# A change to a kernel

A Trainium2 kernel in raw Bass. Each change is traced through the code before it is run; then its result is given, and at the end why.

## The inputs

From the reference program:

~~~python
D_MODEL = 2048
BATCH = 1
SEQ = 256
DEPTH = 1
GRID_W = 64
NA_HEADS = 8
NA_HEAD_DIM = 128
NA_WIDTH = NA_HEADS * NA_HEAD_DIM
NA_MAX_ROWS = 8
NA_COLS = 16
S5_GROUP = 16
S5_GROUPS = 64
S5_WIDTH = S5_GROUP * S5_GROUPS
S5_STATE = 64
D_FF = 256 * (-(-8 * D_MODEL // (3 * 256)))
IN_COLS = 3 * NA_WIDTH + S5_WIDTH + 2 * D_MODEL
LN_EPS = 1e-5
DEEPNORM_ALPHA = (2.0 * DEPTH) ** 0.25
DEEPNORM_BETA = (8.0 * DEPTH) ** -0.25
kernel_name = "hybrid_natten_s5_gated_deepnorm"
_drawn_inputs = setup_inputs
def setup_inputs(seed: int = 0) -> dict:
    key = jax.random.key(seed)
    ks = jax.random.split(key, 32)
    f32 = jnp.float32
    L = DEPTH
    nrm = lambda k, shape, sc: jax.random.normal(k, shape, f32) * sc
    n = jnp.arange(S5_STATE, dtype=f32)
    return {
        "x": nrm(ks[0], (BATCH, SEQ, D_MODEL), 1.0),
        "w_in": nrm(ks[1], (L, D_MODEL, IN_COLS), D_MODEL ** -0.5),
        "b_gate": nrm(ks[2], (L, 2 * D_MODEL), 0.02),
        "na_rpb": nrm(ks[3], (L, NA_HEADS, 2 * NA_MAX_ROWS - 1, 2 * NA_COLS - 1), 0.1),
        "w_na_out": nrm(ks[4], (L, NA_WIDTH, D_MODEL), NA_WIDTH ** -0.5),
        "s5_a_re": -0.5 + nrm(ks[5], (L, 2, S5_GROUPS, S5_STATE), 0.01),
        "s5_a_im": math.pi * n + nrm(ks[6], (L, 2, S5_GROUPS, S5_STATE), 0.01),
        "s5_log_dt": jax.random.uniform(ks[7], (L, 2, S5_GROUPS), f32, math.log(1e-3), math.log(1e-1)),
        "s5_b_re": nrm(ks[8], (L, 2, S5_GROUPS, S5_STATE, S5_GROUP), (2 * S5_GROUP) ** -0.5),
        "s5_b_im": nrm(ks[9], (L, 2, S5_GROUPS, S5_STATE, S5_GROUP), (2 * S5_GROUP) ** -0.5),
        "s5_c_re": nrm(ks[10], (L, 2, S5_GROUPS, S5_GROUP, S5_STATE), (2 * S5_STATE) ** -0.5),
        "s5_c_im": nrm(ks[11], (L, 2, S5_GROUPS, S5_GROUP, S5_STATE), (2 * S5_STATE) ** -0.5),
        "s5_d": nrm(ks[12], (L, S5_GROUPS, S5_GROUP), 1.0),
        "w_glu": nrm(ks[13], (L, S5_WIDTH, S5_WIDTH), S5_WIDTH ** -0.5),
        "b_glu": nrm(ks[14], (L, S5_WIDTH), 0.02),
        "w_s5_out": nrm(ks[15], (L, S5_WIDTH, D_MODEL), S5_WIDTH ** -0.5),
        "w_out": nrm(ks[16], (L, D_MODEL, D_MODEL), DEEPNORM_BETA * D_MODEL ** -0.5),
        "ln1_g": 1.0 + nrm(ks[17], (L, D_MODEL), 0.02),
        "ln1_b": nrm(ks[18], (L, D_MODEL), 0.02),
        "w_ffn_gate": nrm(ks[19], (L, D_MODEL, D_FF), D_MODEL ** -0.5),
        "w_ffn_up": nrm(ks[20], (L, D_MODEL, D_FF), D_MODEL ** -0.5),
        "w_ffn_down": nrm(ks[21], (L, D_FF, D_MODEL), DEEPNORM_BETA * D_FF ** -0.5),
        "ln2_g": 1.0 + nrm(ks[22], (L, D_MODEL), 0.02),
        "ln2_b": nrm(ks[23], (L, D_MODEL), 0.02),
    }
def setup_inputs(seed=0):
    import zlib
    import numpy as np
    out = dict(_drawn_inputs(seed))
    spreads = {}
    factors = {'b_gate': 52.792,
     'na_rpb': 8.0,
     's5_a_re': 64.0,
     's5_a_im': 60.592,
     's5_log_dt': 62.0,
     's5_b_re': 64.0,
     's5_b_im': 64.0,
     's5_c_re': 64.0,
     's5_c_im': 64.0,
     'b_glu': 56.612,
     'ln1_g': 2.712,
     'ln1_b': 2.726,
     'ln2_g': 8.015,
     'ln2_b': 8.153}
    for name, (base, spread) in spreads.items():
        noise = np.random.default_rng([zlib.crc32(name.encode()), seed]).standard_normal(out[name].shape)
        drawn = base * np.exp(spread * noise) if base else spread * noise
        out[name] = __import__('jax').numpy.asarray(drawn.astype(out[name].dtype))
    for name, factor in factors.items():
        out[name] = (out[name] * factor).astype(out[name].dtype)
    return out
~~~

## The kernel

This version passes the check below. Parts that the changes do not touch are left out, as marked.

~~~python
from contextlib import ExitStack
import numpy as np
import concourse.bass as bass
from concourse import mybir
F32 = mybir.dt.float32
F32R = mybir.dt.float32r
I32 = mybir.dt.int32
ALU = mybir.AluOpType
ACT = mybir.ActivationFunctionType
AX = mybir.AxisListType
P = 128
T = 256
TT = T // P
D = 2048
KD = D // P
HEADS = 8
DH = 128
GRID_W = 64
ROWS = T // GRID_W
NA_ROWS = 8
WIN = 16
NW = HEADS * DH
# ... lines 23 to 31 left out
SCALE = DH ** -0.5
X_TO_W = {0: 0, 3: 1, 5: 2, 7: 3}
LAG_P = 3
LAG = 2
XP = 8
HC = 1024
RAW = 4
SPL = 3
PER_F = 12
TILES = 8
Q = 4
NB = T // Q
# ... lines 44 to 50 stand in the diff
H_NA1 = H_LOOP + PER_F * HEADS
H_GLU = H_NA1 + 8
H_NA2 = H_GLU + 8
H_S5O = H_NA2 + 8
H_WO = H_S5O + KD
H_FF = H_WO + 4 * (KD // 2)
H_DN = H_FF + 4 * KF
H_END = H_DN + 4 * (KF // 2)
N_U, N_V, N_LOOP = 0, 8, 12
N_NA1 = N_LOOP + 6 * HEADS
N_GLU, N_NA2, N_S5O = N_NA1 + 8, N_NA1 + 16, N_NA1 + 24
# ... lines 62 to 76 left out
ROWS_N = tuple((d, j, j if d else Q - 1 - j) for d in range(2) for j in range(Q) if (j if d else Q - 1 - j) > 0)
def build(nc, wstream, xT, xtok, b_rows, b_states, c_rows, params, bias, cols, lnrows, out):
    ctx = ExitStack()
    with ctx:
        B0 = (nc.sbuf_base + 63) // 32 * 32
        def at(name, shape, dt, kb):
            return nc.alloc_sbuf_tensor_at(name, shape, dt, offset=B0 + int(kb * 1024))
# ... lines 84 to 89 left out
        ident = at("ident", [P, P], F32, 72)
        col = at("col", [P, 80], F32, 72.75)
        stats = at("stats", [P, TT, 4, 6], F32, 73.125)
        lnm = at("lnm", [P, TT, 8], F32, 73.375)
# ... lines 94 to 99 left out
        vout = at("vout", [P, TT, 512], F32, 122)
# ... lines 101 to 106 left out
        cp = at("cp", [P, 2, 2, TILES, Q + 1, 32], F32, 138)
        wb = at("wb", [P, 2, TILES, NS], F32, 158)
        bt = at("bt", [P, 2, TILES, NS], F32, 162)
        tb = at("tb", [P, 4, Q, 32], F32, 166)
        ef = at("ef", [P, 4, TILES, NB], F32, 168)
        rr = at("rr", [P, TILES, NB], F32, 176)
        mt = at("mt", [P, 2, 2, 4 * NB], F32, 178)
        cm = at("cm", [P, 2, 640], F32, 178)
        sb = at("sb", [P, 2, 2, 4 * NB], F32, 183)
        lk = at("lk", [P, 2, Q + 1, GROUPS], F32, 187)
        lp = at("lp", [P, 2, Q, GROUPS], F32, 104)
        lamT = at("lamT", [P, 2, 2, 2, NS], F32, 106)
        r4 = at("r4", [P, GROUPS], F32, 190)
        base = at("base", [P, GROUPS, BASE], F32, 190.25)
        pt = at("pt", [P, 4, 256], F32, 196.25)
        lags = at("lags", [P, 7, 32], F32, 220.375)
        u4 = at("u4", [P, 2, 4, NB], F32, 200.25)
# ... lines 124 to 132 stand in the diff
        hp = at("hp", [P, TT, D], F32, 162)
        lnrow = at("lnrow", [P, 2, D], F32, 178)
        ev = at("ev", [P, 4, T], F32, 194)
        ev2 = at("ev2", [P, 4, T], F32, 198)
        hT = at("hT", [P, 2, 2, T], F32, 202)
        mrow = at("mrow", [P, TT, P], F32, 206.25)
        xsum = at("xsum", [P, 4, T], F32, 202)
        gsum = at("gsum", [P, 2, T], F32, 202)
        usum = at("usum", [P, 2, T], F32, 204)
        ps = [ctx.enter_context(nc.psum_tensor(f"bank{i}", [P, 512], F32)) for i in range(8)]
        VB, YB, AB, WB = 3, 5, 6, 7
        u_dram = nc.dram_tensor("u_dram", [P, KS, T], F32, kind="Internal").ap()
        lam_dram = nc.dram_tensor("lam_dram", [Q - 1, 2 * KS, 2, 4, 2 * NS], F32, kind="Internal").ap()
# ... lines 146 to 149 left out
        uv_copied, loop_copied, res_added = sem("uv_copied"), sem("loop_copied"), sem("res_added")
# ... lines 151 to 174 left out
        sc_ready, soft_step, exp_ready, sum_inv = sem("sc_ready"), sem("soft_step"), sem("exp_ready"), sem("sum_inv")
        p_ready, tr_ready, pt_ready, pv_done = sem("p_ready"), sem("tr_ready"), sem("pt_ready"), sem("pv_done")
# ... lines 177 to 179 left out
        glu_sig, glu_y, glu_hi, glu_lo = (sem(n) for n in ("glu_sig", "glu_y", "glu_hi", "glu_lo"))
# ... lines 181 to 188 left out
        in_cross, x_cross, x_summed = sem("in_cross"), sem("x_cross"), sem("x_summed")
# ... lines 190 to 196 left out
        def bank_of(n):
            if n < N_V:
                return n
            if n < N_LOOP:
                return (0, 1, 2, 5)[n - N_V]
            if n < N_NA1:
                return n % 3
            if n < N_WO:
                return (0, 1, 2, 3, 4, 7)[(n - N_NA1) % 6]
            if n < N_FF:
                return (5, 6, 4, 7, 0, 1, 2, 3)[n - N_WO]
            if n < N_DN:
                return (n - N_FF) % 6
            return (6 + n - N_DN) % 8
        def bank_before(n):
            return next((o for o in range(n - 1, -1, -1) if bank_of(o) == bank_of(n)), None)
        def taken(n):
            if n < N_LOOP:
                return uv_copied, n + 1
            if n < N_NA1:
                return loop_copied, n - N_LOOP + 1
            if n < N_WO:
                return x_summed, n - N_NA1 + 1
            if n < N_FF:
                return res_added, n - N_WO + 1
# ... lines 222 to 227 stand in the diff
            return (ga if o < 4 else gs)[:, 2 * f + o % 2, :]
        @block.sync
        def _(sp):
            def load(m, c):
                if not (isinstance(m, int) and 12 * m + c < RAW):
                    sp.wait_ge(lo_ready, 12 * m + (c - RAW + 1))
                sp.dma_start(raw[:, c % RAW, :], wstream[bass.ds(12 * m + c, 1), :, :].rearrange("o p n -> p (o n)")
                             ).then_inc(raw_landed[c % RAW], 16)
            def stage_u(f):
                for j in range(Q):
                    sp.dma_start(u4[j::Q, f % 2, :, :], u_dram[:, f, NB * j:NB * j + NB]
# ... lines 239 to 246 left out
            def stage_rows(f, k):
                d, j, n = ROWS_N[k]
                row = lam_dram[n - 1, 2 * f + d, :, :, :].rearrange("g (o q) n -> g o (q n)", o=1)
                sp.dma_start(lrow[j::Q, d, :, :, :].rearrange("p q r n -> p (q r n)"),
# ... lines 251 to 257 left out
            def stage_bias(f):
                sp.dma_start(bm[:, f % 2, :, :], bias[f, :, :].rearrange("p (t n) -> p t n", t=TT)
                             ).then_inc(bias_staged[f % 2], 16)
            def stage_v(f):
                sp.dma_start(vcur[:, f % 2, :, :], v_dram[:, DH * f:DH * f + DH].rearrange("(t p) n -> p t n", p=P)
                             ).then_inc(v_staged[f % 2], 16)
            def stage_tb(f):
# ... lines 265 to 267 left out
                for j in range(Q):
                    o = 32 * (Q - 1 - j)
                    sp.dma_start(tb[j::Q, :, :, :].rearrange("p q j n -> p q (j n)"),
# ... lines 271 to 300 left out
            for f in range(HEADS):
                for j in range(PER_F):
# ... lines 303 to 325 left out
                    if j == 10 and 1 <= f < HEADS - 1:
# ... lines 327 to 368 left out
        def _(pool):
            pool.memset(ident[:, :], 0.0).then_inc(const_step, 1)
            pool.memset(eps1[:, :], EPS).then_inc(const_step, 1)
            pool.wait_ge(const_step, 2)
            pool.affine_select(out=ident[:, :], in_=ident[:, :], compare_op=ALU.not_equal, fill=1.0, base=0,
# ... lines 374 to 440 left out
        def _(act):
            def split_hi(m, c):
# ... lines 443 to 445 left out
                act.activation(whi[:, c % SPL, :], raw[:, c % RAW, :], ACT.Copy).then_inc(hi_ready, 1)
            def store_v(b):
                act.wait_ge(uv_copied, KS + 2 * b + 2)
                act.dma_start(v_dram[:, 512 * b:512 * b + 512].rearrange("(t p) n -> p t n", p=P), vout[:, :, :]
                              ).then_inc(v_stored[b], 16)
            def turn_sign(f):
                act.wait_ge(bs_staged, 16 * f + 16)
                act.activation(bs[:, 1, :, :], bs[:, 1, :, :], ACT.Copy, scale=-1.0).then_inc(bs_turned, 1)
            def keep_lam():
                act.wait_ge(lam_turned, 1)
                v = ps[WB][:, :].rearrange("p (a r n) -> p a r n", a=2, r=2)
                for r in range(2):
                    act.activation(lamT[:, :, :, r, :], v[:, :, r, :].rearrange("p a (g n) -> p a g n", g=2), ACT.Copy,
                                   scale=(1.0, -1.0)[r]).then_inc(lam_kept, 1)
            def spread_c(f):
# ... lines 461 to 465 left out
                for g in range(2):
                    h = slice(64 * g, 64 * g + 64)
                    act.activation(cp[h, f % 2, :, :, :, 16 * g:16 * g + 16].rearrange("p r t j n -> p (r t) j n"),
                                   cm[h, :, :].rearrange("p i (t j n) -> p (i t) j n", j=Q + 1, n=16), ACT.Copy
                                   ).then_inc(c_spread, 1)
            def decay_row(f):
# ... lines 472 to 476 left out
                act.activation(rr[:, :, 1:NB], r4[:, TILES * f:TILES * f + TILES].rearrange("p (t o) -> p t o", o=1)
                               .to_broadcast([P, TILES, NB - 1]), ACT.Copy).then_inc(r_ready, 1)
            def mirror(f):
                h = NB // 2
                act.wait_ge(tab_ready, 2 * f + 2)
                act.activation(ef[:, 0, :, 0:h], ef[:, 0, :, NB - 1:h - 1:-1], ACT.Copy).then_inc(e_mirror, 1)
                act.activation(ef[:, 2, :, 0:h], ef[:, 2, :, NB - 1:h - 1:-1], ACT.Copy, scale=-1.0).then_inc(e_mirror, 1)
                act.wait_ge(e_mirror, 2 * f + 2)
                act.activation(ef[:, 1::2, :, :].rearrange("p e t n -> p e (t n)"),
                               ef[:, 2:3, :, :].rearrange("p e t n -> p e (t n)").to_broadcast([P, 2, TILES * NB]), ACT.Copy,
                               scale=-1.0).then_inc(e_ready, 1)
            def keep_lags(f):
                act.wait_ge(w_round, f + 1)
                if f > 0:
                    act.wait_ge(lags_stored, 16 * f)
                act.activation(lags[:, :, :].rearrange("p m n -> p (m n)"), ps[WB][:, 0:224], ACT.Copy).then_inc(w_evac, 1)
                act.wait_ge(w_evac, f + 1)
                if f > 0:
                    act.wait_ge(tb_staged, 64 * f)
# ... lines 496 to 502 stand in the diff
                act.activation(act16[:, 2 * i:2 * i + 2, 0, :], xraw[:, 2 * i:2 * i + 2, :], ACT.Copy).then_inc(x_hi, 1)
                if i < 2:
                    act.wait_ge(raw_landed[0] if i else half_landed, 16)
                    act.activation(whi[:, 0, 512 * i:512 * i + 512], raw[:, 0, 512 * i:512 * i + 512], ACT.Copy
                                   ).then_inc(hi_ready if i else half_hi, 1)
                elif i in X_TO_W and X_TO_W[i] < 3:
                    split_hi(0, X_TO_W[i])
            for c in range(3, H_LOOP):
                split_hi(0, c)
                if c in U_EVAC:
                    cross_in(U_EVAC.index(c), c - LAG)
                if c - 2 in U_EVAC:
                    t = U_EVAC.index(c - 2)
                    act.wait_ge(uv_copied, t + 1)
# ... lines 517 to 524 left out
                    decay_row(0)
                if c == 31:
                    keep_lags(0)
                if c == H_V + 12:
                    store_v(0)
            def stage_v01():
                for b in range(2):
                    act.wait_ge(v_stored[b], 16)
                for f in range(2):
                    act.dma_start(vcur[:, f, :, :], v_dram[:, DH * f:DH * f + DH].rearrange("(t p) n -> p t n", p=P)
                                  ).then_inc(v_staged[f], 16)
# ... lines 536 to 552 stand in the diff
            def loop_copy(f, o):
                act.wait_ge(w_used, PER_F * f + (H_LOOP + 2 * o + 2))
                if o < 2 and f >= 2:
                    act.wait_ge(sc_ready, f - 1)
                act.activation(loop_home(f, o), ps[bank_of(N_LOOP + o)][:, T:2 * T], ACT.Copy).then_inc(loop_cross, 1)
            for f in range(HEADS):
                for j in range(PER_F):
                    split_hi(0, H_LOOP + PER_F * f + j)
                    if f > 0:
                        if j == 0:
                            softmax_norm(f - 1)
# ... lines 564 to 569 left out
                    if f == 0:
                        if j == 0:
                            mirror(0)
                        if j == 1:
                            act.wait_ge(w_used, H_V + 16)
                            act.wait_ge(v_stored[0], 16)
                            for t in range(TT):
                                act.activation(vout[:, t, :], ps[bank_of(N_V + 2 + t)][:, :], ACT.Copy).then_inc(uv_copied, 1)
# ... lines 578 to 581 left out
                    if j == (11 if f < HEADS - 1 else 9):
                        softmax_exp(f)
                    if f == HEADS - 1:
# ... lines 585 to 602 left out
            def cross(n, used):
# ... lines 604 to 614 left out
                act.activation(xsum[:, k % 4, :], ps[bank_of(n)][:, T:2 * T], ACT.Copy).then_inc(x_cross, 1)
            act.wait_ge(col_landed, 16)
            for j in range(8):
                split_hi(0, H_NA1 + j)
                if j == 0:
                    attn_hi(HEADS - 1)
                    loop_copy(HEADS - 1, 4)
# ... lines 622 to 626 left out
                if j == 2:
                    loop_copy(HEADS - 1, 5)
                if j in (2, 3):
                    b = j - 2
                    act.wait_ge(gelu_done, b + 1)
                    act.activation(act8b[:, 4 * b:4 * b + 4, 0, :], u[:, 4 * b:4 * b + 4, :], ACT.Copy).then_inc(ys_hi, 1)
                if j >= LAG_P:
                    cross(N_NA1 + j - LAG_P, H_NA1 + j - LAG_P + 1)
                if j == 4:
                    act.wait_ge(loop_copied, 6 * HEADS)
                if j >= 4:
                    for t in (2 * j - 8, 2 * j - 7):
                        g = ga[:, t, :]
                        act.activation(g, g, ACT.Sigmoid, bias=col[:, t:t + 1]).then_inc(ga_sig, 1)
            def glu_act(t):
                act.wait_ge(x_summed, N_GLU - N_NA1 + t + 1)
                if t >= 4:
                    act.wait_ge(glu_y, t - 3)
                act.activation(ev2[:, t % 4, :], xsum[:, t % 4, :], ACT.Sigmoid, bias=col[:, 32 + t:33 + t]
# ... lines 646 to 652 stand in the diff
            for j in range(8):
                split_hi(0, H_GLU + j)
                t = 8 + j
                act.activation(ga[:, t, :], ga[:, t, :], ACT.Sigmoid, bias=col[:, t:t + 1]).then_inc(ga_sig, 1)
                if j < LAG_P:
                    cross(N_NA1 + 8 - LAG_P + j, H_GLU - LAG_P + j + 1)
                if j >= LAG_P:
                    cross(N_GLU + j - LAG_P, H_GLU + j - LAG_P + 1)
                if j >= LAG_P + 1:
                    glu_act(j - LAG_P - 1)
            for j in range(8):
# ... lines 664 to 675 left out
                for t in (2 * j, 2 * j + 1):
                    act.activation(gs[:, t, :], gs[:, t, :], ACT.Sigmoid, bias=col[:, 16 + t:17 + t]).then_inc(gs_sig, 1)
# ... lines 678 to 692 left out
            def mid_split_hi(n, b):
                act.wait_ge(mid_ready, n + 1)
                act.activation(mid[:, bass.ds(n, 1), 0, :], ev2[:, b:b + 1, :], ACT.Copy).then_inc(mid_hi, 1)
            def cross_gate(m, i, b, c):
                act.wait_ge(w_used, 12 * m + (H_FF + c + 1))
                act.activation(gsum[:, b, :], ps[bank_of(N_FF + 2 * i)][:, T:2 * T], ACT.Copy).then_inc(g_cross, 1)
            def cross_up(n, i, b, used):
# ... lines 700 to 702 left out
                act.activation(usum[:, b, :], ps[bank_of(N_FF + (2 * i + 1) % 6)][:, T:2 * T], ACT.Copy).then_inc(u_cross, 1)
# ... lines 704 to 713 left out
            act.activation(lnm[:, :, 4:5], lnm[:, :, 1:2], ACT.Sqrt, bias=eps1[:, :]).then_inc(sd_ready, 1)
            def normalise_second(b):
                v = hp[:, 1, b * 512:(b + 1) * 512]
                act.activation(v, v, ACT.Identity, scale=lnm[:, 1, 2:3], bias=lnm[:, 1, 3:4]).then_inc(norm_second, 1)
# ... lines 718 to 720 left out
            for g in range(8):
# ... lines 722 to 725 left out
                act.activation(hT[:, g % 2, 0, :], ps[4 + g % 2][:, 0:T], ACT.Identity, scale=col[:, 40 + t:41 + t],
                               bias=col[:, 56 + t:57 + t]).then_inc(hT_f32, 1)
                act.wait_ge(hT_f32, g + 1)
                act.wait_ge(hT_odd, g + 1)
                act.activation(act16[:, 2 * g:2 * g + 2, 0, :], hT[:, g % 2, :, :], ACT.Copy).then_inc(hT_hi, 1)
# ... lines 731 to 779 left out
            for t in range(TT):
                act.wait_ge(var_ready, 3 + t)
                act.activation(lnm[:, t, 4:5], lnm[:, t, 1:2], ACT.Sqrt, bias=eps1[:, :]).then_inc(sd_ready, 1)
            for t in range(TT):
# ... lines 784 to 786 left out
                act.activation(mrow[0:2, t, :], ps[4][0:2, t * P:(t + 1) * P], ACT.Copy).then_inc(mrow_ready, 1)
                act.wait_ge(ln_step, 4 + 2 * t)
                v = hp[:, t, 1536:D]
                act.activation(v, v, ACT.Identity, scale=lnm[:, t, 2:3], bias=lnm[:, t, 6:7]).then_inc(ln2_norm, 1)
        @block.vector
        def _(dve):
# ... lines 793 to 796 left out
            def low(o, full, hi, s):
                dve.tensor_tensor(o, full, hi.bitcast(F32), ALU.subtract).then_inc(s, 1)
# ... lines 799 to 803 left out
            (ARE, AIM, DT, X, Y, NI, RR, EM, EX, H1, H2, SH, CH, CY, SY, KR, KI, T0, T1, T2, P0, P1) = (
# ... lines 805 to 831 left out
            def angles():
                ts(NI, Y, 1.0 / (2 * np.pi), MAGIC, ALU.mult, ALU.add)
# ... lines 834 to 848 left out
            def whole_angles():
# ... lines 850 to 852 left out
                dve.tensor_copy(PT[:, 0, 0:GROUPS], CY).then_inc(angles_ready, 1)
# ... lines 854 to 872 left out
            def powers(part):
# ... lines 874 to 891 left out
                elif part == 3:
                    a, b = prods(4)
                    tt(lk[:, 0, 1:Q + 1, :], a[:, 0], a[:, 1], ALU.add)
                    tt(lk[:, 1, 1:Q + 1, :], b[:, 0], b[:, 1], ALU.subtract)
# ... lines 896 to 901 left out
            def form_c(f, part):
                wide = lambda v: v.rearrange("p (t j n) -> p t j n", j=Q + 1, n=16)
                cr, ci = (cn[:, f % 2, i, :, :].rearrange("p t (o n) -> p t o n", o=1)
                          .to_broadcast([P, TILES, Q + 1, 16]) for i in range(2))
                powers = [lk[:, i, :, TILES * f:TILES * f + TILES].rearrange("p j (t o) -> p t j o", o=1)
                          .to_broadcast([P, TILES, Q + 1, 16]) for i in range(2)]
# ... lines 908 to 942 left out
            def table(f):
# ... lines 944 to 958 left out
                dve.tensor_tensor(ef[:, 0, :, NB // 2:NB], half[0], half[2], ALU.subtract).then_inc(tab_ready, 1)
                dve.tensor_tensor(ef[:, 2, :, NB // 2:NB], half[1], half[3], ALU.add).then_inc(tab_ready, 1)
            def parameters(j):
# ... lines 962 to 967 left out
                elif j == 5:
                    exp_out(None, DT)
                    tt(X, ARE, DT, ALU.mult)
# ... lines 971 to 979 left out
                elif j == 10:
                    reduce_exp(X)
# ... lines 982 to 990 left out
            dve.memset(S[:, :, :], 0.0).then_inc(warm_ready, 1)
            for i in range(XP):
                dve.wait_ge(x_hi, i + 1)
                low(act16[:, 2 * i:2 * i + 2, 1, :], xraw[:, 2 * i:2 * i + 2, :], act16[:, 2 * i:2 * i + 2, 0, :], x_lo)
                if i < 2:
                    b = slice(512 * i, 512 * i + 512)
                    dve.wait_ge(hi_ready if i else half_hi, 1)
                    low(wlo[:, 0, b], raw[:, 0, b], whi[:, 0, b], lo_ready if i else half_lo)
                elif i in X_TO_W and X_TO_W[i] < 3:
                    split_lo(0, X_TO_W[i])
            for j in range(3, H_V + LAG):
                split_lo(0, j)
# ... lines 1003 to 1009 stand in the diff
                parameters(H_V + j)
                if j in (8, 9):
                    form_c(0, j - 8)
                if j in (13, 14):
                    form_b(0, j - 13)
                if j == 15:
                    table(0)
                if j == 8 + LAG:
                    dve.wait_ge(w_used, H_V + 8)
                    for t in range(TT):
                        dve.tensor_copy(vout[:, t, :], ps[bank_of(N_V + t)][:, :]).then_inc(uv_copied, 1)
            swapped = lambda v: v[:, ::-1, :]
            def scan(f, d):
# ... lines 1023 to 1031 left out
                dve.tensor_tensor(mt[:, 0, :, :], v, e[:, 0:1, :].to_broadcast([P, 2, 4 * NB]), ALU.mult).then_inc(v_read, 1)
# ... lines 1033 to 1042 left out
            def turn_back(f, d):
# ... lines 1044 to 1046 left out
                dve.wait_ge(z_scanned, 2 * i + 2)
                dve.tensor_tensor(mt[:, 0, :, :], z, e[:, 0:1, :].to_broadcast([P, 2, 4 * NB]), ALU.mult).then_inc(p_formed, 1)
                dve.tensor_tensor(mt[:, 1, :, :], swapped(z), e[:, 2:4, :], ALU.mult).then_inc(p_formed, 1)
                dve.wait_ge(p_formed, 2 * i + 2)
                dve.tensor_tensor(z, mt[:, 0, :, :], mt[:, 1, :, :], ALU.add).then_inc(s_ready, 1)
            def finish(f):
                dve.wait_ge(y_done, 2 * f + 2)
                dve.scalar_tensor_tensor(out=u[:, f, :], in0=u[:, f, :], scalar=col[:, 72 + f:73 + f], in1=ps[YB][:, 0:T],
                                         op0=ALU.mult, op1=ALU.add).then_inc(fin_step, 1)
            def softmax_max(f):
                dve.wait_ge(bias_staged[f % 2], 16 * (f // 2) + 16)
# ... lines 1058 to 1067 stand in the diff
                dve.wait_ge(exp_ready, 2 * f + 2)
                dve.reciprocal(sm[:, 3, :], sm[:, 2, :]).then_inc(sum_inv, 1)
            def attn_low(f):
                dve.wait_ge(att_hi, f + 1)
                low(act8a[:, f, 1, :], ps[AB][:, 0:T], act8a[:, f, 0, :], att_lo)
            def loop_add(f, o):
                v = loop_home(f, o)
                dve.wait_ge(loop_cross, 6 * f + o + 1)
                dve.tensor_tensor(v, ps[bank_of(N_LOOP + o)][:, 0:T], v, ALU.add).then_inc(loop_copied, 1)
            dve.wait_ge(col_landed, 16)
            for f in range(HEADS):
                for j in range(PER_F):
# ... lines 1080 to 1092 left out
                    if j == (10 if f < HEADS - 1 else 8):
                        softmax_max(f)
                    if j == (11 if f < HEADS - 1 else 9):
# ... lines 1096 to 1106 left out
            def add_cross(n):
                k = n - N_NA1
                dve.wait_ge(x_cross, k + 1)
                dve.tensor_tensor(xsum[:, k % 4, :], ps[bank_of(n)][:, 0:T], xsum[:, k % 4, :], ALU.add).then_inc(x_summed, 1)
# ... lines 1111 to 1115 left out
            for j in range(8):
                split_lo(0, H_NA1 + j)
                if j == 0:
                    attn_low(HEADS - 1)
                if j in (0, 2):
                    loop_add(HEADS - 1, 4 + j // 2)
                if j in (3, 4):
                    b = 4 * (j - 3)
                    dve.wait_ge(ys_hi, j - 2)
                    low(act8b[:, b:b + 4, 1, :], u[:, b:b + 4, :], act8b[:, b:b + 4, 0, :], ys_lo)
# ... lines 1126 to 1140 left out
                if j >= LAG_P + 2:
                    glu_mult(j - LAG_P - 2)
            for j in range(8):
                split_lo(0, H_NA2 + j)
                if j < LAG_P:
                    add_cross(N_NA2 - LAG_P + j)
                if j >= LAG_P:
                    add_cross(N_NA2 + j - LAG_P)
                    na_mult(8 + j - LAG_P)
                if j < LAG_P + 2:
                    glu_mult(8 - LAG_P - 2 + j)
# ... lines 1152 to 1158 stand in the diff
                dve.wait_ge(x_summed, k + 1)
                dve.wait_ge(gs_sig, t + 1)
                dve.tensor_tensor(gs[:, t, :], xsum[:, k % 4, :], gs[:, t, :], ALU.mult).then_inc(so_gated, 1)
                dve.wait_ge(so_gated, t + 1)
                dve.tensor_tensor(ga[:, t, :], gs[:, t, :], ga[:, t, :], ALU.add).then_inc(mix_ready, 1)
            def mix_low(t):
                dve.wait_ge(mix_hi, t + 1)
                low(act16[:, t, 1, :], ga[:, t, :], act16[:, t, 0, :], mix_lo)
            for j in range(KD):
                split_lo(0, H_S5O + j)
                if j < LAG_P:
# ... lines 1170 to 1175 left out
            def residual(n, h, t, b):
# ... lines 1177 to 1181 left out
                dve.scalar_tensor_tensor(out=v, in0=v, scalar=ALPHA, in1=ps[bank_of(n)][:, :], op0=ALU.mult, op1=ALU.add
# ... lines 1183 to 1189 left out
            def moments():
                dve.wait_ge(stat_ready, 8)
                for t in range(TT):
                    dve.bn_aggr(lnm[:, t, 0:2], stats[:, t, :, :].rearrange("p a b -> p (a b)")).then_inc(var_ready, 1)
                dve.wait_ge(var_ready, TT)
# ... lines 1195 to 1209 left out
            for j in range(32):
# ... lines 1211 to 1217 left out
                if j % 8 == 1 and j > 8:
                    for t in range(TT):
# ... lines 1220 to 1222 left out
            for t in range(TT):
                residual(N_WO + 6 + t, H_WO + 31, t, 3)
            moments()
            def normalise(b):
                for t in range(1 if b < 2 else TT):
# ... lines 1228 to 1239 left out
            for g in range(8):
# ... lines 1241 to 1243 left out
                low(act16[:, 2 * g:2 * g + 2, 1, :], hT[:, g % 2, :, :], act16[:, 2 * g:2 * g + 2, 0, :], hT_lo)
# ... lines 1245 to 1257 left out
            def gate_sum(n, i, b):
                dve.wait_ge(g_cross, n + 1)
                dve.tensor_tensor(gsum[:, b, :], ps[bank_of(N_FF + 2 * i)][:, 0:T], gsum[:, b, :], ALU.add
                                  ).then_inc(g_summed, 1)
            def up(n, i, b):
                dve.wait_ge(u_cross, n + 1)
                dve.tensor_tensor(usum[:, b, :], ps[bank_of(N_FF + (2 * i + 1) % 6)][:, 0:T], usum[:, b, :], ALU.add
# ... lines 1265 to 1268 left out
            def mid_low(n, r):
                dve.wait_ge(mid_hi, n + 1)
                low(mid[:, bass.ds(n, 1), 1, :], ev2[:, r:r + 1, :], mid[:, bass.ds(n, 1), 0, :], mid_lo)
# ... lines 1272 to 1290 left out
            def dn_evac(b):
                for t in range(TT):
# ... lines 1293 to 1322 left out
        def _(pe):
            def wait_split(m, c):
                pe.wait_ge(lo_ready, 12 * m + (c + 1))
            def prod_w(m, c, act, k0, kn, bank, start, stop, ready=None):
                s = c % SPL
                for i in range(kn):
# ... lines 1329 to 1331 left out
                    pe.matmul(bank[:, :], whi[:, s, i * P:(i + 1) * P], both, start=start and i == 0, stop=stop and i == kn - 1)
                for i in range(kn):
                    mm = pe.matmul(bank[:, 0:T], wlo[:, s, i * P:(i + 1) * P], act[:, k0 + i, 0, :], start=False,
                                   stop=stop and i == kn - 1, skip_group_check=True)
                mm.then_inc(w_used, 1)
            def prod_b(c, act, k0, banks, start, stop, rows_apart=False):
                s = c % SPL
                for n in range(2 * TT):
# ... lines 1340 to 1345 left out
                    mm = pe.matmul(banks[t][:, :], b, hi, start=False, stop=stop and i == 1)
                    if rows_apart and n == 1:
                        mm.then_inc(first_row, 1)
                mm.then_inc(w_used, 1)
            def wait_bank(n):
                o = bank_before(n)
                if o is not None:
                    pe.wait_ge(*taken(o))
            def x_split(kt):
                if kt % 2 == 0:
                    pe.wait_ge(x_lo, kt // 2 + 1)
                if kt == 4:
# ... lines 1358 to 1364 stand in the diff
                if h == 0:
                    wait_bank(N_U + n)
                if j == 0:
                    pe.wait_ge(half_lo, 1)
                else:
                    wait_split(0, j)
                prod_w(0, j, act16, 8 * h, 8, ps[bank_of(N_U + n)], h == 0, h == 1,
                       x_split if n == 0 else None)
            def turn_lam():
                pe.wait_ge(lam_ready, 1)
                pe.wait_ge(const_step, 3)
                pe.wait_ge(uv_copied, 8)
                for i in range(4):
                    mm = pe.transpose(ps[WB][:, i * P:(i + 1) * P],
                                      lp[:, i % 2, i // 2 * 2:i // 2 * 2 + 2, :].rearrange("p n g -> p (n g)"), ident[:, :])
                mm.then_inc(lam_turned, 1)
            def blocks(f):
# ... lines 1382 to 1387 left out
                for d in range(2):
                    for r in range(2):
                        for q in range(4):
                            c = cp[:, f % 2, r, 4 * d + q, 0:Q, :]
                            mm = pe.matmul(ps[WB][32 * q:32 * q + 32, (0 if d else 96):(128 if d else 224)], bs[:, r, 4 * d + q, :],
                                           c[:, ::-1, :] if d else c, start=d == 0 and r == 0, stop=d == 1 and r == 1,
                                           skip_group_check=True)
                mm.then_inc(w_round, 1)
            def s5_in(f):
# ... lines 1397 to 1400 left out
                else:
                    pe.wait_ge(uv_copied, 5)
                for first in range(2):
                    for n in range(8):
                        q, r = n // 2, n % 2
                        o = r * 4 * NB + q * NB
                        for d in range(2):
                            g = slice(64, 128) if first != d else slice(0, 64)
                            ut = u4[g, f % 2, q, ::-1] if d else u4[g, f % 2, q, :]
                            mm = pe.matmul(ps[VB + d][g, o:o + NB], wb[g, r, 4 * d + q, :], ut, start=True, stop=True)
                            if first == 1 and n == 7:
                                mm.then_inc(v_ready, 1)
            def s5_out(f, d):
                if d == 0:
# ... lines 1415 to 1417 left out
                    else:
                        pe.wait_ge(uv_copied, 12)
                    for j in range(Q):
                        for q in range(4):
                            pe.matmul(ps[YB][32 * q:32 * q + 32, j * NB:j * NB + NB], tb[:, q, j, :], u4[:, f % 2, q, :],
                                      start=j == 0, stop=False, skip_group_check=True)
                pe.wait_ge(s_ready, 2 * f + d + 1)
                for j in range(Q):
                    for r in range(2):
                        for q in range(4):
                            s = sb[:, d, r, q * NB:q * NB + NB - 1]
                            lo = j * NB + (0 if d else 1)
                            mm = pe.matmul(ps[YB][32 * q:32 * q + 32, lo:lo + NB - 1],
                                           cp[:, f % 2, r, 4 * d + q, Q - j if d else j + 1, :], s[:, ::-1] if d else s,
                                           start=False, stop=d == 1 and j == Q - 1 and r == 1, skip_group_check=True)
                mm.then_inc(y_done, 1)
            def scores(f):
                pe.wait_ge(loop_copied, 6 * f + 2)
# ... lines 1436 to 1456 stand in the diff
                if j % 8 == 0:
                    wait_bank(n)
                    wait_bank(n + 1)
                wait_split(0, H_V + j)
                prod_b(H_V + j, act16, 2 * (j % 8), [ps[bank_of(n)], ps[bank_of(n + 1)]], j % 8 == 0, j % 8 == 7)
                if j == 4:
                    turn_lam()
                if j == 13:
                    blocks(0)
                if j == 15:
                    s5_in(0)
            for f in range(HEADS):
                for j in range(PER_F):
# ... lines 1470 to 1478 left out
                    prod_w(0, c, act16, 8 * (j % 2), 8, ps[bank_of(n)], j % 2 == 0, j % 2 == 1)
                    if f > 0 and j == 1:
                        attend(f - 1)
                    if j == (7 if f < HEADS - 1 else 5):
# ... lines 1483 to 1485 left out
                    if j == (11 if f < HEADS - 1 else 9):
# ... lines 1487 to 1490 left out
                    if j == 10 and f == HEADS - 1:
                        attend(f)
            def last_head(kt):
                if kt == HEADS - 1:
                    pe.wait_ge(att_lo, HEADS)
            for j in range(24):
# ... lines 1497 to 1505 left out
                prod_w(0, h, act8b if 8 <= j < 16 else act8a, 0, 8, ps[bank_of(n)], True, True,
                       last_head if j == 0 else None)
            for j in range(KD):
                wait_bank(N_S5O + j)
                wait_split(0, H_S5O + j)
                if j == 0:
                    pe.wait_ge(glu_lo, KS)
                prod_w(0, H_S5O + j, act8b, 0, 8, ps[bank_of(N_S5O + j)], True, True)
            for j in range(32):
# ... lines 1515 to 1521 left out
                prod_b(H_WO + j, act16, 2 * (j % 8), [ps[bank_of(n)], ps[bank_of(n + 1)]], j % 8 == 0, j % 8 == 7, j == 31)
            def h_rows(g):
# ... lines 1524 to 1530 left out
                for e in range(2):
                    for t in range(TT):
                        mm = pe.transpose(ps[4 + 2 * e + g % 2][:, t * P:(t + 1) * P],
                                          hp[:, t, (2 * g + e) * P:(2 * g + e + 1) * P], ident[:, :])
                mm.then_inc(hT_psum, 1)
# ... lines 1536 to 1544 left out
            for c, (o, h) in enumerate(FF_ORDER):
# ... lines 1546 to 1548 left out
                prod_w(0, H_FF + c, act16, 8 * h, 8, ps[bank_of(N_FF + o)], h == 0, h == 1,
# ... lines 1550 to 1552 left out
            def ff(m, count=3):
                for i in range(count):
                    for q in range(4):
# ... lines 1556 to 1559 left out
                        prod_w(m, H_FF + 4 * i + q, act16, 8 * (q % 2), 8, ps[bank_of(n)], q % 2 == 0, q % 2 == 1)
# ... lines 1561 to 1563 left out
            for j in range(4 * (KF // 2)):
# ... lines 1565 to 1572 left out
                prod_b(H_DN + j, mid, 2 * i, [ps[bank_of(n)], ps[bank_of(n + 1)]], i == 0, i == KF // 2 - 1,
                       j == 4 * (KF // 2) - 1)
            def turn_shift(t):
                pe.wait_ge(ln_step, 4 + 2 * t)
                pe.transpose(ps[4][0:2, t * P:(t + 1) * P], lnm[:, t, 6:8], ident[:, :]).then_inc(ln2_turned, 1)
# ... lines 1578 to 1589 left out
def kernel(**inputs):
    import concourse.bacc as bacc
    from concourse.bass_utils import run_bass_kernel_spmd
    a = {n: np.asarray(v) for n, v in inputs.items()}
    w = a["w_in"][0]
    def kind_a(m):
        k, n = m.shape
        return m.reshape(k // 1024, 8, P, n // P, P).transpose(3, 0, 2, 1, 4).reshape(-1, P, HC)
    def kind_b(m):
        k, n = m.shape
        return m.reshape(k // 256, 2, P, n // 512, 512).transpose(3, 0, 2, 1, 4).reshape(-1, P, HC)
    q, k, v, u, g1, g2 = np.split(w, [NW, 2 * NW, 3 * NW, 3 * NW + SW, 3 * NW + SW + D], axis=1)
    qa, ka = kind_a(q).reshape(8, 2, P, HC), kind_a(k).reshape(8, 2, P, HC)
    g1a, g2a = kind_a(g1).reshape(8, 4, P, HC), kind_a(g2).reshape(8, 4, P, HC)
    loop = np.concatenate([qa, ka, g1a, g2a], axis=1).reshape(-1, P, HC)
    na = kind_a(a["w_na_out"][0])
    ff = np.concatenate([kind_a(a["w_ffn_gate"][0]).reshape(KF, 2, P, HC),
                         kind_a(a["w_ffn_up"][0]).reshape(KF, 2, P, HC)], axis=1).reshape(-1, P, HC)
    ff[0:12] = ff[[2 * n + h for n, h in FF_ORDER]]
    wstream = np.concatenate([kind_a(u)[[2 * n + h for n, h in U_ORDER]], kind_b(v), loop, na[:8], kind_a(a["w_glu"][0]), na[8:],
                              kind_a(a["w_s5_out"][0]), kind_b(a["w_out"][0]), ff, kind_b(a["w_ffn_down"][0])])
    x = a["x"][0][TOK]
    xT = x.T.reshape(KD, P, T).transpose(1, 0, 2)
    def states(m):
        return m.reshape(2, KS, 4, 2, NS).transpose(3, 4, 1, 0, 2).reshape(P, GROUPS)
    log_dt = np.broadcast_to(a["s5_log_dt"][0][:, :, None], (2, GROUPS, NS))
    params = np.stack([states(a["s5_a_re"][0]), states(a["s5_a_im"][0]), states(log_dt)], axis=1)
    b = np.stack([a["s5_b_re"][0], a["s5_b_im"][0]]).reshape(2, 2, KS, 4, 2, NS, GC).transpose(4, 5, 2, 0, 1, 3, 6)
    c = np.stack([a["s5_c_re"][0], a["s5_c_im"][0]]).reshape(2, 2, KS, 4, 2, GC, NS).transpose(4, 6, 2, 0, 1, 3, 5)
    c_rows = c.reshape(P, KS, 256)
    b_states = np.zeros((2, NS, KS, 2, 2, 4, 2, GC), np.float32)
    for g in range(2):
        b_states[g, :, :, :, :, :, g, :] = b[g]
    b_states = b_states.reshape(P, KS, 512)
    b_rows = np.stack([a["s5_b_re"][0], a["s5_b_im"][0]]).reshape(2, 2, KS, 4, 2, NS, GC).transpose(4, 6, 2, 0, 1, 3, 5)
    b_rows = np.repeat(b_rows.reshape(2 * GC, 1, KS, 1024), Q, axis=1).reshape(P, KS, 1024)
    rpb = a["na_rpb"][0]
    bias = np.full((HEADS, 2, GRID_W, TT, ROWS, GRID_W), -1e30, np.float32)
    for t in range(TT):
        for rl in range(2):
            row = NA_ROWS - 1 - (2 * t + rl)
            for qc in range(GRID_W):
# ... lines 1632 to 1638 stand in the diff
    arrays = {"wstream": wstream, "xT": xT, "xtok": x, "b_rows": b_rows, "b_states": b_states, "c_rows": c_rows, "params": params, "bias": bias, "cols": cols,
              "lnrows": lnrows}
    arrays = {n: np.ascontiguousarray(v) for n, v in arrays.items()}
    nc = bacc.Bacc("TRN2", target_bir_lowering=False, num_devices=1, dynamic_dma_scratch_size=1024)
    args = {n: nc.dram_tensor(n, v.shape, F32, kind="ExternalInput").ap() for n, v in arrays.items()}
    out = nc.dram_tensor("out", (T, D), F32, kind="ExternalOutput").ap()
    build(nc, out=out, **args)
    r = run_bass_kernel_spmd(nc, [arrays], core_ids=[0])
    y = np.empty((T, D), np.float32)
    y[TOK] = r.results[0]["out"]
    return y.reshape(1, T, D)
~~~

## The check

Each version is built for the chip and then run in the instruction-level simulator with its race detector on. The run must end, and the outputs must be finite and agree with the reference within bounds. A version can fail by a data race, a semaphore race, a deadlock, NaN or inf, wrong values, a read of memory that it has not written, or a refusal by the build. The simulator fills memory that was never written with NaN and refuses most reads of bytes that still belong to an earlier tile.

## Change 1, to the kernel above

~~~diff
--- before.py
+++ after.py
@@ -44,7 +44,8 @@
 AT, BT = 4, 8
 BASE = 2 * AT + 2 * BT
 O_AC, O_AS, O_BC, O_BS = 0, AT, 2 * AT, 2 * AT + BT
-TOK = np.arange(T).reshape(NB, Q).T.reshape(-1)
+BAND, SHIFT = 160, 96
+TOK = np.arange(T).reshape(ROWS, GRID_W).T.reshape(-1)
 H_U = 0
 H_V = H_U + 2 * KS
 H_LOOP = H_V + 2 * KS
@@ -124,9 +125,9 @@
         cn = at("cn", [P, 2, 2, TILES, 16], F32, 202.25)
         vcur = at("vcur", [P, 2, TT, DH], F32, 206.25)
         qk = at("qk", [P, 2, 2, T], F32, 208.25)
-        bm = at("bm", [P, 2, TT, T], F32, 212.25)
-        S = at("S", [P, TT, T], F32, 216.25)
-        PT = at("PT", [P, TT, T], F32, 218.25)
+        bm = at("bm", [P, 2, TT, BAND], F32, 212.25)
+        S = at("S", [P, TT, T + SHIFT], F32, 214.75)
+        PT = at("PT", [P, TT, BAND], F32, 217.5)
         sm = at("sm", [P, 4, TT], F32, 220.25)
         act8b = at("act8b", [P, KS, 2, T], F32R, 130)
         mid = at("mid", [P, KF, 2, T], F32R, 74)
@@ -222,6 +223,14 @@
             if n < N_DN:
                 return (g_silu, mid_ready)[(n - N_FF) % 2], (n - N_FF) // 2 + 1
             return res_added, 8 + n - N_DN + 1
+        def in_blocks(v):
+            return v.rearrange("p (j r b) -> p j r b", j=Q, r=ROWS)
+        def from_tokens(v):
+            return v.rearrange("p (b j r) -> p j r b", j=Q, r=ROWS)
+        def in_tokens(v):
+            return v.rearrange("p (b j r) -> p b j r", j=Q, r=ROWS)
+        def from_blocks(v):
+            return v.rearrange("p (j r b) -> p b j r", j=Q, r=ROWS)
         def loop_home(f, o):
             if o < 2:
                 return qk[:, f % 2, o, :]
@@ -496,7 +505,7 @@
                 act.dma_start(lag_dram, lags[:, :, :].rearrange("p m n -> p (m n)")).then_inc(lags_stored, 16)
             def cross_in(t, c):
                 act.wait_ge(w_used, c + 1)
-                act.activation(u[:, t, :], ps[bank_of(N_U + t)][:, T:2 * T], ACT.Copy).then_inc(in_cross, 1)
+                act.activation(in_blocks(u[:, t, :]), from_tokens(ps[bank_of(N_U + t)][:, T:2 * T]), ACT.Copy).then_inc(in_cross, 1)
             act.dma_start(scratch[:, 0:3, :], params).then_inc(par_landed, 16)
             for i in range(XP):
                 act.wait_ge(x_landed[i], 16)
@@ -536,17 +545,17 @@
             def softmax_norm(f):
                 act.wait_ge(sum_inv, f + 1)
                 for t in range(TT):
-                    act.activation(S[:, t, :], S[:, t, :], ACT.Copy, scale=sm[:, 3, t:t + 1]).then_inc(p_ready, 1)
+                    act.activation(S[:, t, 0:BAND], S[:, t, 0:BAND], ACT.Copy, scale=sm[:, 3, t:t + 1]).then_inc(p_ready, 1)
             def softmax_exp(f):
                 act.wait_ge(soft_step, 3 * f + 3)
                 for t in range(TT):
-                    act.activation(S[:, t, :], S[:, t, :], ACT.Exp, bias=sm[:, 1, t:t + 1],
+                    act.activation(S[:, t, 0:BAND], S[:, t, 0:BAND], ACT.Exp, bias=sm[:, 1, t:t + 1],
                                    accum_out=sm[:, 2, t:t + 1]).then_inc(exp_ready, 1)
             def pt_copy(f):
                 act.wait_ge(tr_ready, f + 1)
                 if f > 0:
                     act.wait_ge(pv_done, f)
-                act.activation(PT[:, :, :].rearrange("p t n -> p (t n)"), ps[AB][:, :], ACT.Copy).then_inc(pt_ready, 1)
+                act.activation(PT[:, :, :].rearrange("p t n -> p (t n)"), ps[AB][:, 0:TT * BAND], ACT.Copy).then_inc(pt_ready, 1)
             def attn_hi(f):
                 act.wait_ge(pv_done, f + 1)
                 act.activation(act8a[:, f, 0, :], ps[AB][:, 0:T], ACT.Copy).then_inc(att_hi, 1)
@@ -646,7 +655,7 @@
                                ).then_inc(glu_sig, 1)
             def glu_split(t):
                 act.wait_ge(glu_y, t + 1)
-                act.activation(act8b[:, t, 0, :], u[:, t, :], ACT.Copy).then_inc(glu_hi, 1)
+                act.activation(in_tokens(act8b[:, t, 0, :]), from_blocks(u[:, t, :]), ACT.Copy).then_inc(glu_hi, 1)
             def mix_split(t):
                 act.wait_ge(mix_ready, t + 1)
                 act.activation(act16[:, t, 0, :], ga[:, t, :], ACT.Copy).then_inc(mix_hi, 1)
@@ -1003,7 +1012,7 @@
                 if j in U_EVAC:
                     t = U_EVAC.index(j)
                     dve.wait_ge(in_cross, t + 1)
-                    dve.tensor_tensor(u[:, t, :], ps[bank_of(N_U + t)][:, 0:T], u[:, t, :], ALU.add).then_inc(uv_copied, 1)
+                    dve.tensor_tensor(in_blocks(u[:, t, :]), from_tokens(ps[bank_of(N_U + t)][:, 0:T]), in_blocks(u[:, t, :]), ALU.add).then_inc(uv_copied, 1)
                 parameters(j)
             for j in range(LAG, 16):
                 split_lo(0, H_V + j)
@@ -1058,10 +1067,10 @@
                 dve.wait_ge(sc_ready, f + 1)
                 if f > 0:
                     dve.wait_ge(tr_ready, f)
-                dve.scalar_tensor_tensor(out=S[:, :, :], in0=ps[AB][:, :].rearrange("p (t n) -> p t n", t=TT), scalar=SCALE,
+                dve.scalar_tensor_tensor(out=S[:, :, 0:BAND], in0=ps[AB][:, 0:TT * BAND].rearrange("p (t n) -> p t n", t=TT), scalar=SCALE,
                                          in1=bm[:, f % 2, :, :], op0=ALU.mult, op1=ALU.add).then_inc(soft_step, 1)
                 dve.wait_ge(soft_step, 3 * f + 1)
-                dve.tensor_reduce(sm[:, 0, :], S[:, :, :], AX.X, ALU.max).then_inc(soft_step, 1)
+                dve.tensor_reduce(sm[:, 0, :], S[:, :, 0:BAND], AX.X, ALU.max).then_inc(soft_step, 1)
                 dve.wait_ge(soft_step, 3 * f + 2)
                 dve.tensor_scalar(sm[:, 1, :], sm[:, 0, :], -1.0, None, ALU.mult).then_inc(soft_step, 1)
             def softmax_inverse(f):
@@ -1152,7 +1161,7 @@
                 if j >= 4:
                     for t in (2 * (j - 4), 2 * (j - 4) + 1):
                         dve.wait_ge(glu_hi, t + 1)
-                        low(act8b[:, t, 1, :], u[:, t, :], act8b[:, t, 0, :], glu_lo)
+                        low(in_tokens(act8b[:, t, 1, :]), from_blocks(u[:, t, :]), in_tokens(act8b[:, t, 0, :]), glu_lo)
             def s5o_evac(t):
                 k = N_S5O + t - N_NA1
                 add_cross(N_S5O + t)
@@ -1358,7 +1367,7 @@
                     wait_split(0, 0)
             def keep_busy(bank, count):
                 for i in range(count):
-                    pe.matmul(bank[:, 0:T], S[:, 0, 0:P], S[:, 0, :], start=True, stop=True)
+                    pe.matmul(bank[:, 0:T], S[:, 0, 0:P], S[:, 0, 0:T], start=True, stop=True)
             pe.wait_ge(warm_ready, 1)
             keep_busy(ps[7], 7)
             for j, (n, h) in enumerate(U_ORDER):
@@ -1436,21 +1445,24 @@
                 if f > 0:
                     pe.wait_ge(att_lo, f)
                 for t in range(TT):
-                    mm = pe.matmul(ps[AB][:, t * T:(t + 1) * T], qk[:, f % 2, 0, t * P:(t + 1) * P], qk[:, f % 2, 1, :],
+                    mm = pe.matmul(ps[AB][:, t * BAND:(t + 1) * BAND], qk[:, f % 2, 0, t * P:(t + 1) * P],
+                                   qk[:, f % 2, 1, t * SHIFT:t * SHIFT + BAND],
                                    start=True, stop=True)
                 mm.then_inc(sc_ready, 1)
             def transposes(f):
                 pe.wait_ge(p_ready, 2 * f + 2)
-                for b in range(TT):
-                    for t in range(TT):
-                        mm = pe.transpose(ps[AB][:, (b * TT + t) * P:(b * TT + t + 1) * P], S[:, t, b * P:(b + 1) * P],
-                                          ident[:, :])
+                flat = S[:, :, :].rearrange("p t n -> p (t n)")
+                pe.transpose(ps[AB][:, 0:P], flat[:, 0:P], ident[:, :])
+                pe.transpose(ps[AB][:, P:BAND], flat[0:32, T:T + P], ident[0:32, 0:32])
+                pe.transpose(ps[AB][:, BAND + 32:2 * BAND], flat[:, T + P:2 * T], ident[:, :])
+                mm = pe.transpose(ps[AB][:, BAND:BAND + 32], flat[96:P, P:T], ident[96:P, 96:P])
                 mm.then_inc(tr_ready, 1)
             def attend(f):
                 pe.wait_ge(pt_ready, f + 1)
                 pe.wait_ge(v_staged[f % 2], 16 * (f // 2) + 16)
                 for b in range(TT):
-                    mm = pe.matmul(ps[AB][:, 0:T], vcur[:, f % 2, b, :], PT[:, b, :], start=b == 0, stop=b == TT - 1)
+                    mm = pe.matmul(ps[AB][:, SHIFT * b:SHIFT * b + BAND], vcur[:, f % 2, b, :], PT[:, b, :], start=b == 0, stop=b == TT - 1,
+                                   skip_group_check=True)
                 mm.then_inc(pv_done, 1)
             for j in range(16):
                 n = N_V + 2 * (j // 8)
@@ -1632,7 +1644,7 @@
                 c0 = min(max(qc - WIN // 2, 0), GRID_W - WIN)
                 bias[:, rl, qc, t, :, c0:c0 + WIN] = rpb[:, row:row + ROWS, c0 - qc + WIN - 1:c0 - qc + 2 * WIN - 1]
     bias = bias.transpose(0, 3, 1, 2, 4, 5).reshape(HEADS, T, T)[:, TOK][:, :, TOK]
-    bias = bias.reshape(HEADS, TT, P, T).transpose(0, 2, 1, 3).reshape(HEADS, P, TT * T)
+    bias = np.stack([bias[:, t * P:(t + 1) * P, t * SHIFT:t * SHIFT + BAND] for t in range(TT)], axis=2).reshape(HEADS, P, TT * BAND)
     cols = np.concatenate([a["b_gate"][0].reshape(32, P), a["b_glu"][0].reshape(8, P), a["ln1_g"][0].reshape(KD, P),
                            a["ln1_b"][0].reshape(KD, P), a["s5_d"][0].reshape(KS, P)]).T
     lnrows = np.stack([a["ln1_g"][0], a["ln1_b"][0], a["ln2_g"][0], a["ln2_b"][0]])
~~~

### Trace

**Step 1. Hunks in order.**
- Constants: `BAND, SHIFT = 160, 96`; `TOK` becomes column-major over a 4 x 64 grid.
- SBUF: `bm` is [P,2,2,160], `S` is [P,2,352] at 214.75, `PT` is [P,2,160] at 217.5.
- New views `in_blocks`, `from_tokens`, `in_tokens`, `from_blocks`.
- `cross_in` and the DVE add reorder `u`. `glu_split` and its `low` reorder `act8b`.
- `softmax_norm`, `softmax_exp`, `softmax_max` and `pt_copy` are cut to 160 columns per tile.
- `keep_busy` reads `S[:, 0, 0:T]`.
- `scores`, `transposes` and `attend` work on bands in bank `AB`.
- The host packs `bias` into bands.
- No semaphore count or wait changes.

**Step 2. Token order.** `np.arange(T).reshape(ROWS, GRID_W).T` puts token 64r+c at position 4c+r. The scan needs token Q·n+j at j·NB+n. With c = 4b+j, token 64r+4b+j = 4(16r+b)+j, so n = 16r+b and the block position is 64j+16r+b. `in_blocks` splits "(j r b)" as 4,4,16, which is that. The source position is 4(4b+j)+r = 16b+4j+r, which is "(b j r)" in `from_tokens`. Trial: r=1, c=5 is token 69. Position 21 has b=1, j=1, r=1, and goes to 64+16+1=81 = j·64+17, and 17·4+1=69. The order agrees.

**Step 3. Do the two halves of `u` agree?** ACT copies columns T:2T through the permutation. DVE waits `in_cross`, adds columns 0:T through the same permutation, and writes the identical `in_blocks` view in place. Each output element reads only its own address. `uv_copied` is still incremented by that add, so the DRAM staging reads finished block-ordered data. The views have three free dimensions [4,4,16]; the Trainium skill's page on DVE scalar operands gives `s3s3d3_tt` three 3-D patterns, and the partition dimension is separate from an operand's step/count pairs. Only one tensor input is in PSUM.

**Step 4. Back to positions.** `ys_hi` and its `low` still copy `u` plainly, so the GLU product, sigmoid and gated `u` are all block ordered. `glu_split` then writes `in_tokens(act8b)`, walking b,j,r contiguously, from `from_blocks(u)` with steps 1,64,16. Block position 81 (j=1,r=1,b=1) lands at 16+4+1=21. The low half uses the same three views, and its `bitcast(F32)` keeps the element size. `prod_w` for `H_S5O` waits `glu_lo, KS`, so S5 output is in position order, as `gs` and `ga` are. The input uses `[TOK]` and the output `y[TOK]`. Does the changed order break in-place reuse of `act8b`? The bytes per tile t and the waits `glu_y`, `glu_hi` are unchanged, so the permutation stays inside the same 256 columns.

**Step 5. Does the band hold every allowed key?** Tile 0 has query columns 0..31. Column 31 has c0=23 and keys through column 38, so the last position is 155, below 160. Tile 1 starts at column 32, c0=24, first position 96 = SHIFT. Its end is 96+160=256. The host slices `t*SHIFT:t*SHIFT+BAND` with `axis=2`, giving [8,128,2,160], which matches `bias[f]` rearranged with t=2. Excluded keys were -1e30, whose exponentials were zero, so maxima and sums are unchanged.

**Step 6. Space.** `bm`: 2·2·160·4=2560 B, 212.25 to 214.75. `S`: 2·352·4=2816 B, ending 217.5. `PT`: 1280 B, ending 218.75, below `sm` at 220.25. `qk` ends at 212.25. The offsets are multiples of 32 B. `PT[:, 0, 0:GROUPS]`, with GROUPS=64 from the size of `r4`, still fits in 160. Some allocations and parameter code are left out.

**Step 7. `scores`.** Columns are 0:160 and 160:320 of `AB`, 1280 B within a 2 KiB bank. The moving operand is `qk` 0:160, then 96:256. The second `start=True` clears bits over the bank, not data, and nothing accumulates afterwards onto tile 0. `softmax_max` reads 0:320, all written.

**Step 8. Transposes, and is the padding of `S` written?** Flat tile 1 begins at 352, so key k of tile 1 sits at 352+k-96 = 256+k.
- `flat[:, 0:128]`: tile 0 queries, keys 0..127, to `AB` 0:128.
- `flat[0:32, 256:384]`: queries 128..159, keys 0..127, to 128:160. Flat 256..351 is padding.
- `flat[:, 384:512]`: queries 128..255, keys 128..255, to 192:320.
- `flat[96:128, 128:256]`: queries 96..127, keys 128..255, to 160:192. Flat 160..255 is padding.

`dve.memset(S[:, :, :], 0.0)` fills all 704 columns and PE waits `warm_ready`. The visible later writes touch only 0:BAND of each tile, so the padding is zero for f=0, f=3 and f=7 alike. The outputs cover 0:320 on all 128 partitions, so `pt_copy` reads nothing stale.

**Step 9. Are the 32-row transposes legal and safe?** Input and identity start together at 0 or at 96. The skill's TensorE page allows start partitions 0/32/64/96. The diagonal block `ident[96:P, 96:P]` is an identity. Its PSUM page warns that different row tiles must not write one bank at the same time. The issue order is full array, rows 0..31, full array, rows 96..127: each small one is separated from the other by a full-array transpose sharing its row group. No disjoint row groups are adjacent. Matmuls also complete in program order, so `tr_ready` on the fourth covers all four.

**Step 10. `attend` with overlapping columns.** b=0 writes 0:160 with start, clearing the bank's bits and setting 0..159. b=1 writes 96:256 without start: 96..159 add, 160..255 overwrite because their bits are clear. `skip_group_check=True` is given. Could a query need an omitted tile? Queries below 96 are columns up to 23, whose keys end at column 30, position 123. Queries from 160 are columns from 40, with c0 at least 32, first key 128. Both need only the tile that is present. `attn_hi` reads 0:256, all written after `pv_done`.

**Step 11. Reuse across heads.** `softmax_max(f)` waits `tr_ready, f` before overwriting `S`; `pt_copy(f)` waits `pv_done, f` before `PT`; `scores(f)` waits `att_lo, f` before bank `AB`. The narrower accesses are subsets of the old protected uses. In `keep_busy`, `S[:, 0, 0:T]` keeps 256 columns and reads initialised data.

**Step 12. Weighing.** No fault was found. The riskiest new access is the flat read across `S` padding with 32-row transposes at partition 96; the full `memset` of `S` and the interleaved full-array transposes close it. Remaining doubt lies in a builder restriction on that row position and in unseen users of the moved buffers. The version is forecast to pass.

Verdict before the run: it passes the check (chance of passing: 85 in 100).

### Result

The version failed with a data race.

~~~text
PsumBankConflict: PSUM bank conflict (core 0): PE WRITE(bank6) and the earlier PE WRITE(bank6) both use PSUM bank 6, partitions 0-31, and nothing orders them: the earlier instruction is PE instruction #831 and engine PE is only synchronized with PE instructions through #749. PSUM collision: two Tensor Engine matmuls from different row tiles (stationary operands at SBUF partitions 0 and 96, tiling mode 32x128) write the same PSUM bank quadrant (partitions 0-127 and 0-127) without ordering. The PE array runs different row tiles of one tiling mode concurrently; on trn2 this is NRT error 1004 (PSUM_COLLISION) at 4 or more fp32 columns per matmul and silently wrong sums at 1-2 columns.
Prior Instruction I-6288 :  PE Matmult out=[dt.float32@bank6_set+128:[[512, 128], [1, 32]]] in=[dt.float32@ident_53_set:[[128, 32], [1, 32]], dt.float32@S_91_set+256:[[704, 32], [1, 128]]] start_tensor_calc=True stop_tensor_calc=True is_transpose=True tile_size=(32, 128) tile_position=(0, 0) 
Current Instruction I-6290 :  PE Matmult out=[dt.float32@bank6_set+160:[[512, 128], [1, 32]]] in=[dt.float32@ident_53_set+12384:[[128, 32], [1, 32]], dt.float32@S_91_set+67712:[[704, 32], [1, 128]]] start_tensor_calc=True stop_tensor_calc=True is_transpose=True tile_size=(32, 128) tile_position=(96, 0)  update:S[tr_ready]++1
~~~

## Trying a fix

I-6288 is the transpose of `flat[0:32, T:T + P]` (row tile 0, S+256, bank 6 columns 128..159). I-6290 is that of `flat[96:P, P:T]` (row tile 96, S+67712 = 96·704+128, columns 160..191), which carries `tr_ready`. Both write all 128 partitions of `AB`. Change 1 brought in these 32-row operands; the old transposes used 128 rows. The full-array transpose between them supplies no wait: PE is synchronized only through #749, while the earlier write is #831. Disjoint columns do not help, since the bank is shared. A repair must order the two row tiles, give them separate banks or stop using them. Contracting all 128 query rows against 32 columns of `ident` selects the same queries with one full row tile, and needs no semaphore or second bank. The printed code shows no other such pair in this change.

~~~diff
--- before.py
+++ after.py
@@ -1454,7 +1454,7 @@
                 flat = S[:, :, :].rearrange("p t n -> p (t n)")
                 pe.transpose(ps[AB][:, 0:P], flat[:, 0:P], ident[:, :])
-                pe.transpose(ps[AB][:, P:BAND], flat[0:32, T:T + P], ident[0:32, 0:32])
+                pe.matmul(ps[AB][:, P:BAND], flat[:, T:T + P], ident[:, 0:32], start=True, stop=True)
                 pe.transpose(ps[AB][:, BAND + 32:2 * BAND], flat[:, T + P:2 * T], ident[:, :])
-                mm = pe.transpose(ps[AB][:, BAND:BAND + 32], flat[96:P, P:T], ident[96:P, 96:P])
+                mm = pe.matmul(ps[AB][:, BAND:BAND + 32], flat[:, P:T], ident[:, 96:P], start=True, stop=True)
                 mm.then_inc(tr_ready, 1)
             def attend(f):
~~~

Every write in `transposes` now spans all 128 rows, so no two row tiles meet in bank 6. The products give queries 128..159 and 96..127, on the same columns as before; the unwanted rows meet zeros of `ident` and hold finite probabilities or padding. Semaphore counts and space stay the same. The second `start=True` clears only bits, and nothing accumulates there. The risk left is a second hidden fault: left-out code writing the padding of `S`, or a moved buffer overlapping. A pass is likely. Chance of passing: 84 in 100.

The patched version passed the check.

The run confirms that the row-tile conflict is gone and that no other fault appears in the simulator; the patched version was not run on a chip. The patch cures the fault: the printed `transposes` now uses only 128-row operands, with no added wait. The bands and token order stay. Given up are the two 32-row operands and the transpose mode of those calls, now ordinary matmuls. No other place needs mending.

## Why change 1 failed

The deciding rule is on the Trainium skill's PSUM page: different row tiles may not write one bank and quadrant at the same time, and software must order them. Queue order alone does not count, and the checker did not accept the full-array transpose between the two as an ordering. Before the change all four transposes contracted over 128 rows, so no two row tiles existed. Whether that full-array transpose keeps the pair apart on a chip is open (not run).

The trace in hindsight. Step 9 went wrong. It cited the right rule, then closed it with "each small one is separated from the other by a full-array transpose sharing its row group. No disjoint row groups are adjacent." The rule asks for software ordering, and the step gave no source for taking an interposed operation as one. It added that "Matmuls also complete in program order"; that supports a single `tr_ready` increment on the last transpose, but does not show that writes from two row tiles never overlap.

The printed code was enough: two different start partitions, one bank, all output partitions in both, and no wait between the calls. Step 12 then named this place as the riskiest and credited "the interleaved full-array transposes" with closing it.

The band, padding and token-order arithmetic in steps 2, 5, 8 and 10 holds on recount, and the patched version keeps it and passes.

To carry over. When a change adds TensorE operations on fewer than 128 contraction rows, list the start partition, bank and output quadrants of each. Two different row tiles of one tiling mode on one bank and quadrant need a wait or an explicit drain between them, separate banks or separate quadrants, or a form that uses one row tile, such as all 128 rows; a matmul or transpose placed between them is not an established ordering.
